# A change to a kernel

A Trainium2 kernel in raw Bass. Each change is traced through the code before it is run; then its result is given, and at the end why.

## The inputs

From the reference program:

~~~python
D_MODEL = 1024
BATCH = 1
SEQ = 1024
DEPTH = 1
N_MIXERS = 4
EPS = 1e-6
LN_EPS = 1e-5
CHUNK = 128
D_FF = 4 * D_MODEL
GM_WIDTH = 2 * D_MODEL
GM_GROUPS = 8
GM_GDIM = GM_WIDTH // GM_GROUPS
S5_WIDTH = D_MODEL
S5_GROUP = 16
S5_GROUPS = S5_WIDTH // S5_GROUP
S5_STATE = 64
S5_DT_MIN = 1e-3
S5_DT_MAX = 1e-1
RET_HEADS = max(4, D_MODEL // 256)
RET_DK = D_MODEL // RET_HEADS
RET_DV = 2 * RET_DK
RET_QD = RET_HEADS * RET_DK
RET_VD = RET_HEADS * RET_DV
ROPE_BASE = 10000.0
SC_WIDTH = D_MODEL
CONV_WIDTH = 3
kernel_name = "interleaved_hybrid_gmlp_s5_retnet_shortconv"
~~~

The reference program's inputs, by name, type and shape:

~~~text
x: float32 [1, 1024, 1024]
norm1_g: float32 [1, 1024]
norm2_g: float32 [1, 1024]
mlp_w1: float32 [1, 1024, 4096]
mlp_w2: float32 [1, 4096, 1024]
final_g: float32 [1024]
a_w_in: float32 [1, 1024, 4096]
a_ln_g: float32 [1, 2048]
a_ws: float32 [1, 8, 128, 128]
a_bs: float32 [1, 8, 128]
a_w_out: float32 [1, 2048, 1024]
b_w_in: float32 [0, 1024, 1024]
b_log_dt: float32 [0, 64]
b_a_re: float32 [0, 64, 64]
b_a_im: float32 [0, 64, 64]
b_b_re: float32 [0, 64, 64, 16]
b_b_im: float32 [0, 64, 64, 16]
b_c_re: float32 [0, 64, 16, 64]
b_c_im: float32 [0, 64, 16, 64]
b_d: float32 [0, 1024]
b_w_glu: float32 [0, 1024, 2048]
c_w_in: float32 [0, 1024, 6144]
c_gn_g: float32 [0, 2048]
c_w_out: float32 [0, 2048, 1024]
d_w_in: float32 [0, 1024, 3072]
d_conv_w: float32 [0, 3, 1, 1024]
d_w_out: float32 [0, 1024, 1024]
~~~

## The kernel

This version passes the check below. Parts that the changes do not touch are left out, as marked.

~~~python
from contextlib import ExitStack
import concourse.bass as bass
from concourse import mybir
F32 = mybir.dt.float32
F32R = mybir.dt.float32r
ALU = mybir.AluOpType
ACT = mybir.ActivationFunctionType
P = 128
T = 1024
D = 1024
W = 2 * D
F = 4 * D
GROUPS = 8
NB = 512
MT = T // P
KT = D // P
JT = W // P
BANKS = 8
QT = NB // P
WARM_UP = 4
EPS = 1e-6
LN_EPS = 1e-5
SINGLES = 8
DOUBLES = 3
SUMMED = [2, 3, 4, 5, 6, 7]
S_SINGLE = ["a11", "a12", "s2", "s1", "s3", "s4", "a22"]
S_DOUBLE = ["a11", "s1", "s2", "s4", "s3", "a12", "a22"]
COMBOS = ["a12", "s2", "s1", "s3", "s4", "a22"]
REGIONS = ["a11", "a12", "a22", "s2", "s3", "s4", "s1"]
OUT_ORDER = [0, 1, 2, 4, 3, 5, 6, 7]
READY = [(0, 1), (2, 4), (3, 5, 6), (7,)]
BLOCKS = ["c11", "c22", "c12", "c21"]
CHAIN_START = {0, 1, 3}
CHAIN_START_DOUBLE = {0, 1, 5}
def kind(n):
    return "v" if n < 2 else "u" if n < 4 else "hid"
def slot(n, pos):
    return 7 * n + pos + (7 if n >= 4 else 0)
def slot_double(d, pos):
    return 28 + pos if d == 0 else 63 + 7 * (d - 1) + pos
def unit(n, pos, k):
    return 4 * (7 * n + pos) + k + (56 if n >= 4 else 0)
def unit_double(d, pos, k):
    return (112 if d == 0 else 280 + 56 * (d - 1)) + 8 * pos + k
def done(u):
    return u + 2
def t_sum(n, i):
    return 4 * n + i + 1 + (8 if n >= 4 else 0)
def t_sum_double(d, i):
    return (16 if d == 0 else 40 + 8 * (d - 1)) + i + 1
def acted_count(n, blk, m):
    i = BLOCKS.index(blk)
    return (12 * n if n < 4 else 48 + 16 * (n - 4)) + 4 * i + m + 1
def relu_count(n, blk, m):
    return 12 * (n - 4) + 4 * BLOCKS.index(blk) + m + 1
def block_piece(n, blk, m):
    return 16 * n + 4 * BLOCKS.index(blk) + m + 1
def norm_count(n, blk, m):
    return 16 * (n - 2) + 4 * ["c11", "c12", "c22", "c21"].index(blk) + m + 1
def s_sum(n, i):
    return 4 * SUMMED.index(n) + (1 - i if n == 3 and i < 2 else i) + 1
def stored(s, n):
    return 16 * (SUMMED.index(n) + (0 if s in ("s1", "s2") and n > 3 else 1))
def places(n):
    odd = n in (1, 3, 4, 6)
    return {"b11": 2 if odd else 0, "b21": 3 if odd else 1, "b12": 0 if odd else 2, "b22": 1 if odd else 3}
def trunk(nc, x, norm1_g, norm2_g, mlp_w1, mlp_w2, final_g, a_w_in, a_ln_g, a_ws, a_bs, a_w_out, out):
# ... lines 68 to 74 left out
    with ExitStack() as ctx:
        def at(name, shape, offset, dt=F32):
            return nc.alloc_sbuf_tensor_at(name, shape, dt, offset=offset)
        def sem(name):
            return ctx.enter_context(nc.semaphore(name))
        BASE = 4224
        REGION = 16384
        HALF = 8192
# ... lines 83 to 87 left out
        def region(name):
            return BASE + REGION * REGIONS.index(name)
# ... lines 90 to 103 left out
        def view(offset, blocks):
            first = (offset - BASE) // 2048
            return memory[:, first:first + blocks, :]
# ... lines 107 to 128 left out
        def tiny(name, shape):
            size = 4
            for s in shape[1:]:
                size *= s
            t = at(name, shape, tiny_at[0])
            tiny_at[0] += (size + 31) // 32 * 32
            return t
# ... lines 136 to 158 left out
        ps = ctx.enter_context(nc.psum_tensor("banks", [P, BANKS, NB], F32))
        sums_dram = nc.dram_tensor("sums", [len(SUMMED), 7, P, QT * NB], F32).ap()
        v_dram = nc.dram_tensor("v_blocks", [2, 4, P, QT * NB], F32).ap()
        y_dram = nc.dram_tensor("y_blocks", [4, P, QT * NB], F32).ap()
        def sums_of(n, s):
            return sums_dram[SUMMED.index(n), REGIONS.index(s)].rearrange("p (k s) -> p k s", s=NB)
        def v_of(n, blk):
            return v_dram[n, BLOCKS.index(blk)].rearrange("p (k s) -> p k s", s=NB)
        def y_of(blk):
            return y_dram[BLOCKS.index(blk)].rearrange("p (k s) -> p k s", s=NB)
        def weight(n, b):
            kb, fb = int(b[1]) - 1, int(b[2]) - 1
            if n < 4:
                c = (W + D * n if n < 2 else D * (n - 2)) + NB * fb
                return w_in_v[:, 4 * kb:4 * kb + 4, c:c + NB]
            kb = 1 - kb
            c = D * (n - 4) + NB * fb
            return w1_v[:, 4 * kb:4 * kb + 4, c:c + NB]
        def weight_double(d, h, b):
            kb, fb = int(b[1]) - 1, int(b[2]) - 1
            source, first = (w_out_v, 8 * h) if d == 0 else (w2_v, 16 * (d - 1) + 8 * h)
            return source[:, first + 4 * kb:first + 4 * kb + 4, NB * fb:NB * (fb + 1)]
        def summed_of(d, h):
            return (2, 4, 6)[d] + h
# ... lines 183 to 238 left out
        def set_of(s):
            return range(4 * (s % 2), 4 * (s % 2) + 4)
        def chain_set(n):
            return set_of(slot(n, 0))
        def other_set(n):
            return set_of(slot(n, 1))
        def left_buffer(d, half):
            turn = half + (14 if d == 2 else 0)
            return turn % 3
        def left_index(d, half):
            b = left_buffer(d, half)
            if b == 2:
                return (region("a22") - BASE) // 2048
            return (q_at - BASE) // 2048 + 4 * ((0 if d == 0 else 2) + b)
        def right_index(pos):
            place = {0: "s2", 1: "s2", 2: "s1", 3: "s4", 4: "s3", 5: "s2", 6: "s1"}[pos]
            return (region(place) - BASE) // 2048
        def pair_entry(d, pos, k):
            return 4 if (d, pos, k) == (2, 6, 7) else (k + 2) % 4
        def left_first(d, pos, k):
            return left_buffer(d, 2 * pos + k // 4) == 2
        def pair_of(d, pos, k):
            i = left_index(d, 2 * pos + k // 4) + k % 4
            j = right_index(pos) + k
            i, j = min(i, j), max(i, j)
            return memory[:, i:j + 1:j - i, :]
        Y_FINAL = {"c12": 3, "c22": 4, "c11": 5, "c21": 6}
        def filled(eng, what, bank):
            eng.wait_ge(full[bank], fill[what, bank] + 1)
        def emptied(eng, what, bank):
            eng.wait_ge(drained[bank], fill[what, bank] + 1)
        def y_final(eng, blk):
            for bank in set_of(slot_double(0, Y_FINAL[blk])):
                emptied(eng, ("double", 0, Y_FINAL[blk]), bank)
        def combo_high_count(n, s):
            return (10 if n == 4 else 0) + 4 + COMBOS.index(s) + 1
        def combo_low_count(n, s):
            return (10 if n == 4 else 0) + 4 + COMBOS.index(s) + 1
        block = ctx.enter_context(nc.Block())
        @block.tensor
        def _(pe):
            def begin_fill(what, bank):
                fill[what, bank] = fills[bank]
                if fills[bank]:
                    pe.wait_ge(drained[bank], fills[bank])
                fills[bank] += 1
# ... lines 285 to 316 left out
            def double_unit(d, pos, k):
                pe.wait_ge(low_done, unit_double(d, pos, k) + 1)
                e = (k + 2) % 4
                left, right = (0, 1) if left_first(d, pos, k) else (1, 0)
                for m in range(4):
                    bank = set_of(slot_double(d, pos))[m]
                    if k == 0:
                        begin_fill(("double", d, pos), bank)
                    c = slice(m * P, (m + 1) * P)
                    products(bank, pair_high[e][:, left, c], pair_low[e][:, left, c],
                             pair_high[e][:, right, :], pair_low[e][:, right, :],
                             k == 0 and pos in CHAIN_START_DOUBLE, k == 7, m == 0)
            def last_units():
                for m in range(4):
                    bank = set_of(slot_double(2, 6))[m]
                    c = slice(m * P, (m + 1) * P)
                    for k in range(4, 8):
                        if m == 0:
                            pe.wait_ge(low_done, unit_double(2, 6, k) + 1)
                        e = pair_entry(2, 6, k)
                        left, right = (0, 1) if left_first(2, 6, k) else (1, 0)
                        products(bank, pair_high[e][:, left, c], pair_low[e][:, left, c],
                                 pair_high[e][:, right, :], pair_low[e][:, right, :], False, k == 7, m == 0)
            def mini(n, blk):
# ... lines 341 to 351 left out
            def warm(count):
                for _ in range(count):
                    nc.tensor.matmul(ps[:, 0, 0:P], ident[:, :], ident[:, :], start=True, stop=True)
# ... lines 355 to 433 left out
            double(0)
            for n in range(4, 8):
                single(n)
            double(1)
            double(2)
            last_units()
        @block.sync
        def _(sp):
            counts = {}
            def load(key, dst, src, signal, name):
                counts[name] = counts.get(name, 0) + 16
                landed[key] = (signal, counts[name])
                sp.dma_start(dst, src).then_inc(signal, 16)
            def load_weight(n, b):
                i = places(n)["b11" if b == "b21 again" else b]
                load((b, n), quarter[i][:, :, :], weight(n, b[0:3]), quarter_landed[i], f"quarter{i}")
            pair_place = {"b11": pair_b11, "b12": pair_b12, "b22": pair_b22, "b21": pair_b11}
            pair_sem = {"b11": "b11", "b12": "b12", "b22": "b22", "b21": "b11"}
            def load_pair(d, b):
                for h in range(2):
                    load((b, d, h), pair_place[b][:, 4 * h:4 * h + 4, :], weight_double(d, h, b),
                         pair_landed[pair_sem[b], h], f"pair_{pair_sem[b]}_{h}")
            def load_left(d, half):
                pos, h = half // 2, half % 2
                n = summed_of(d, h)
                s = S_DOUBLE[pos]
                b = left_buffer(d, half)
                dst = left3 if b == 2 else quarter[(0 if d == 0 else 2) + b]
                signal = left3_landed if b == 2 else quarter_landed[(0 if d == 0 else 2) + b]
                name = "left3" if b == 2 else f"quarter{(0 if d == 0 else 2) + b}"
                sp.wait_ge(sum_stored[s], stored(s, n))
                load(("left", d, half), dst[:, :, :], sums_of(n, s), signal, name)
            def left_freed(d, half):
                if half >= 3:
                    old = half - 3
                    sp.wait_ge(low_done, unit_double(d, old // 2, 4 * (old % 2) + 3) + 1)
                elif d == 2:
                    old = half + 11
                    sp.wait_ge(low_done, unit_double(1, old // 2, 4 * (old % 2) + 3) + 1)
                elif half == 2:
                    n = 3 if d == 0 else 7
                    filled(sp, ("product", n, 6), set_of(slot(n, 6))[3])
                else:
                    n = 3 if d == 0 else 7
                    sp.wait_ge(low_done, unit(n, 4 + half, 3) + 1)
            def store_sum(n, s, src):
                sp.dma_start(sums_of(n, s), src).then_inc(sum_stored[s], 16)
            def block_ready(n, blk):
                if kind(n) == "u":
                    sp.wait_ge(gated, block_piece(n - 2, blk, 3))
                elif kind(n) == "v" and blk == "c21":
                    for bank in chain_set(n):
                        emptied(sp, ("product", n, 6), bank)
                else:
                    sp.wait_ge(acted, acted_count(n, blk, 3))
            def store_block(n, blk):
                block_ready(n, blk)
                if kind(n) == "v":
                    sp.dma_start(v_of(n, blk), block_of[blk]).then_inc(v_stored[blk], 16)
                else:
                    store_sum(n, {"c11": "a11", "c22": "a22", "c12": "a12"}[blk], block_of[blk])
            def store_s(n, i):
                s, src = [("s3", spare[:, :, :]), ("s1", block_of["c21"]), ("s2", block_of["c22"]),
                          ("s4", block_of["c12"])][i]
                sp.wait_ge(s_summed, s_sum(n, i))
                store_sum(n, s, src)
            def load_v(n, blk):
                held = n - 2
                sp.wait_ge(v_stored[blk], 16 * (held + 1))
                if blk == "c12":
                    load(("v", n, blk), block_of["c21"], v_of(held, blk), v12_landed, "v12")
                else:
                    load(("v", n, blk), spare[:, :, :], v_of(held, blk), spare_landed, "spare")
            def previous_rest(n):
                if n >= 0 and kind(n) == "u":
                    store_block(n, "c22")
                    store_block(n, "c12")
                if n >= 0 and kind(n) == "v":
                    store_block(n, "c21")
            def single(n):
                prev = n - 1 if n != 4 else -1
                previous_rest(prev)
                if prev in SUMMED:
                    store_s(prev, 0)
                if prev in SUMMED:
                    store_s(prev, 1)
                    store_s(prev, 2)
                if kind(n) == "u":
                    if prev in SUMMED:
                        sp.wait_ge(sum_stored["s3"], 16 * (SUMMED.index(prev) + 1))
                    load_v(n, "c11")
                if prev in SUMMED:
                    store_s(prev, 3)
                if kind(n) == "u":
                    if prev in SUMMED:
                        sp.wait_ge(sum_stored["s1"], stored("s1", prev))
                    else:
                        sp.wait_ge(v_stored["c21"], 16 * (prev + 1))
                        sp.wait_ge(ln_counted, block_piece(prev, "c21", 3))
                    load_v(n, "c12")
                sp.wait_ge(low_done, unit(n, 3, 3) + 1)
                load_weight(n, "b21 again")
                if n in (3, 7):
                    filled(sp, ("product", n, 2), set_of(slot(n, 2))[3])
                    load_pair(0 if n == 3 else 1, "b11")
                if kind(n) == "v" or kind(n) == "hid":
                    store_block(n, "c11")
                if kind(n) == "u":
                    for bank in other_set(n):
                        filled(sp, ("mini", n, "c11"), bank)
                    load_v(n, "c22")
                    store_block(n, "c11")
                if n not in (3, 7):
                    sp.wait_ge(low_done, unit(n, 4, 3) + 1)
                    load_weight(n + 1, "b11")
                    sp.wait_ge(t_summed, t_sum(n, 3))
                    load_weight(n + 1, "b12")
                    sp.wait_ge(low_done, unit(n, 5, 3) + 1)
                    load_weight(n + 1, "b21")
                else:
                    d = 0 if n == 3 else 1
                    left_freed(d, 0)
                    load_left(d, 0)
                    filled(sp, ("product", n, 4), set_of(slot(n, 4))[3])
                    load_pair(d, "b12")
                    left_freed(d, 1)
                    load_left(d, 1)
                if kind(n) != "u":
                    store_block(n, "c22")
                if n not in (3, 7):
                    sp.wait_ge(low_done, unit(n, 6, 3) + 1)
                    load_weight(n + 1, "b22")
                else:
                    filled(sp, ("product", n, 5), set_of(slot(n, 5))[3])
                    load_pair(d, "b22")
                if kind(n) != "u":
                    store_block(n, "c12")
                if kind(n) == "u":
                    for bank in other_set(n):
                        filled(sp, ("mini", n, "c22"), bank)
                    load_v(n, "c21")
            def load_rows(d, blk):
                load(("rows", d, blk), block_of[blk],
                     {"c11": x_v[:, 0:4, 0:NB], "c12": x_v[:, 0:4, NB:], "c21": x_v[:, 4:8, 0:NB],
                      "c22": x_v[:, 4:8, NB:]}[blk] if d == 0 else y_of(blk), rows_landed[blk], f"rows_{blk}")
            def double(d):
                def left(half):
                    left_freed(d, half)
                    load_left(d, half)
                if d < 2:
                    n = 3 if d == 0 else 7
                    last = 16 * (SUMMED.index(n) + 1)
                    previous_rest(n)
                    left(2)
                    if d == 0:
                        left(4)
                    store_s(n, 0)
                    sp.wait_ge(sum_stored["a11"], last)
                    if d == 1:
                        sp.wait_ge(y_stored["c11"], 16)
                    load_rows(d, "c11")
                    if d == 1:
                        store_s(n, 1)
                        left(3)
                        left(4)
                    if d == 0:
                        for bank in chain_set(3):
                            filled(sp, ("mini", 3, "c21"), bank)
                        sp.dma_start(final_b[:, :], final_g.rearrange("(a d) -> a d", a=1).to_broadcast([P, D]))\
                          .then_inc(final_landed, 16)
                        sp.wait_ge(low_done, unit_double(0, 1, 7) + 1)
                        sp.wait_ge(t_summed, t_sum_double(0, 3))
                        load_pair(0, "b21")
                        left(6)
                    if d == 1:
                        store_s(n, 2)
                        left(5)
                        store_s(n, 3)
                    for blk, s in (("c22", "s2"), ("c21", "s1"), ("c12", "s4")):
                        if d == 0 and blk == "c12":
                            store_s(n, 3)
                        if d == 1 and blk == "c12":
                            left(6)
                        if d == 0 and blk != "c12":
                            sp.wait_ge(s_summed, s_sum(n, 2))
                        else:
                            sp.wait_ge(sum_stored[s], stored(s, n))
                        if d == 1:
                            sp.wait_ge(y_stored[blk], 16)
                        load_rows(d, blk)
                else:
                    left(2)
                    left(3)
                    left(4)
                    left(5)
                if d > 0:
                    sp.wait_ge(low_done, unit_double(d, 1, 7) + 1)
                    sp.wait_ge(t_summed, t_sum_double(d, 3))
                    load_pair(d, "b21")
                if d == 2:
                    left(6)
                if d == 0:
                    sp.wait_ge(t_summed, t_sum(3, 3))
                    load_weight(4, "b11")
                    sp.wait_ge(low_done, unit(3, 6, 3) + 1)
                    load_weight(4, "b21")
                for half in (7, 8):
                    left(half)
                if d == 1:
                    sp.wait_ge(low_done, unit_double(1, 3, 7) + 1)
                    sp.wait_ge(t_summed, t_sum_double(1, 5))
                    load_pair(2, "b22")
                for half in (9, 10):
                    left(half)
                if d == 1:
                    sp.wait_ge(low_done, unit_double(1, 4, 7) + 1)
                    load_pair(2, "b12")
                if d == 0:
                    y_final(sp, "c12")
                    sp.dma_start(y_of("c12"), block_of["c12"]).then_inc(y_stored["c12"], 16)
                for half in (11, 12):
                    left(half)
                if d == 1:
                    sp.wait_ge(low_done, unit_double(1, 5, 7) + 1)
                    load_pair(2, "b11")
                    left_freed(2, 0)
                    load_left(2, 0)
                left(13)
                if d == 1:
                    left_freed(2, 1)
                    load_left(2, 1)
                if d == 0:
                    y_final(sp, "c22")
                    sp.dma_start(y_of("c22"), block_of["c22"]).then_inc(y_stored["c22"], 16)
                    y_final(sp, "c11")
                    sp.dma_start(y_of("c11"), block_of["c11"]).then_inc(y_stored["c11"], 16)
                    sp.wait_ge(low_done, unit_double(0, 6, 3) + 1)
                    load_weight(4, "b12")
                    sp.wait_ge(low_done, unit_double(0, 6, 7) + 1)
                    load_weight(4, "b22")
                    y_final(sp, "c21")
                    sp.dma_start(y_of("c21"), block_of["c21"]).then_inc(y_stored["c21"], 16)
            for m in range(4):
                sp.dma_start(rows[:, m], x_v[:, m]).then_inc(x_landed[m], 16)
            sp.dma_start(quarter[0][:, 0:1, :], weight(0, "b11")[:, 0:1, :]).then_inc(first_landed, 16)
            load(("b11", 0), quarter[0][:, 1:4, :], weight(0, "b11")[:, 1:4, :], quarter_landed[0], "quarter0")
            for m in range(4, MT):
                sp.dma_start(rows[:, m], x_v[:, m]).then_inc(x_landed[m], 16)
            load_weight(0, "b21")
            load_weight(0, "b12")
            load_weight(0, "b22")
            sp.dma_start(ws_nat[:, :, :], ws_v).then_inc(ws_landed, 16)
            sp.dma_start(bias[:, :, :].rearrange("p g t -> p (g t)"),
                         a_bs.rearrange("a g t -> a (g t)").to_broadcast([P, GROUPS * P])).then_inc(bias_landed, 16)
            for n in range(4):
                single(n)
            double(0)
            for n in range(4, 8):
                single(n)
            double(1)
            double(2)
            for i, m in enumerate(OUT_ORDER[0:7]):
                sp.wait_ge(o_done, i + 1)
                sp.wait_ge(o_done_b, i + 1)
                sp.dma_start(out_v[:, m], rows[:, m]).then_inc(out_stored, 16)
            sp.wait_ge(o_done, MT)
            sp.dma_start(out_v[:, 7, 0:NB], rows[:, 7, 0:NB]).then_inc(out_stored, 16)
            sp.wait_ge(last_stored, 16)
            sp.wait_ge(out_stored, 16 * MT)
        @block.scalar
        def _(act):
            act.dma_start(gain_rows[0:KT, :], norm1_g.rearrange("a (k p) -> (a k) p", p=P)).then_inc(gains_landed, 16)
            act.dma_start(gain_rows[KT:2 * KT, :], norm2_g.rearrange("a (k p) -> (a k) p", p=P))\
               .then_inc(gains_landed, 16)
            act.dma_start(gain_rows[2 * KT:, :], a_ln_g.rearrange("a (k p) -> (a k) p", p=P)).then_inc(gains_landed, 16)
            def right_ready(n, pos):
                if pos in (0, 1, 5):
                    act.wait_ge(*landed[["b11", "b21", "", "", "", "b22"][pos], n])
                else:
                    act.wait_ge(t_summed, t_sum(n, {2: 1, 3: 0, 4: 2, 6: 3}[pos]))
            def right_place(n, pos):
                return quarter[places(n)[{0: "b11", 1: "b21", 2: "b21", 3: "b11", 4: "b12", 5: "b22", 6: "b21"}[pos]]]
            def split_high(n, pos, k):
                if pos == 7:
                    n, pos = n + 1, 0
                u = unit(n, pos, k)
                if u == 0:
                    act.wait_ge(first_landed, 16)
                else:
                    right_ready(n, pos)
                if n == 4 and pos == 0 and k < 2:
                    act.wait_ge(unit_begun, done(unit_double(0, 6, 6)))
                elif n == 4 and pos == 0:
                    filled(act, ("double", 0, 6), set_of(slot_double(0, 6))[3])
                elif u >= 4 and k < 3:
                    act.wait_ge(unit_begun, done(u - 4))
                elif u >= 4:
                    before = (n, pos - 1) if pos else (n - 1, 6)
                    filled(act, ("product", *before), set_of(slot(*before))[3])
                nc.scalar.activation(ring_high[k][:, :], right_place(n, pos)[:, k, :], ACT.Copy)\
                  .then_inc(high_done, 1)
            def split_pair_high(d, pos, k):
                if pos == 7:
                    d, pos = d + 1, 0
                u, h = unit_double(d, pos, k), k // 4
                if d == 0 and pos in (1, 2) and h == 1:
                    act.wait_ge(s_summed, s_sum(3, pos))
                else:
                    act.wait_ge(*landed["left", d, 2 * pos + h])
                if pos in (0, 3, 5):
                    act.wait_ge(*landed[["b11", "", "", "b22", "", "b21"][pos], d, h])
                else:
                    act.wait_ge(t_summed, t_sum_double(d, {1: 0, 2: 2, 4: 4, 6: 6}[pos] + h))
                j = 8 * pos + k
                last = 3 if d == 0 else 7
                if d < 2 and j < 2:
                    filled(act, ("product", last, 1), set_of(slot(last, 1))[3])
                elif d < 2 and j == 2:
                    act.wait_ge(unit_begun, done(u - 5))
                elif d < 2 and j == 3:
                    filled(act, ("product", last, 6), set_of(slot(last, 6))[3])
                elif (d, pos, k) == (2, 6, 7):
                    act.wait_ge(low_done, unit_double(2, 4, 7) + 1)
                elif k != 3:
                    act.wait_ge(unit_begun, done(u - 4))
                else:
                    before = (d, pos - 1) if pos else (d - 1, 6)
                    filled(act, ("double", *before), set_of(slot_double(*before))[3])
                nc.scalar.activation(pair_high[pair_entry(d, pos, k)][:, :, :], pair_of(d, pos, k), ACT.Copy)\
                  .then_inc(high_done, 1)
            def next_high(n, k):
                if n in (3, 7):
                    split_pair_high(0 if n == 3 else 1, 0, k)
                else:
                    split_high(n, 7, k)
            def evict_turned(n, blk, banks, steps=range(4)):
                dst = {"a11": raw_a11, "a12": raw_a12, "a21": raw_a21, "a22": raw_a22}[blk]
                kb = int(blk[2]) - 1
                if n == 4 and blk in ("a11", "a12"):
                    act.wait_ge(low_done, unit_double(0, 4 if blk == "a11" else 3, 7) + 1)
                for k in steps:
                    f = 4 * kb + k if n == 0 else 4 * (1 - kb) + k
                    gain = g1[:, f:f + 1] if n == 0 else g2[:, f:f + 1]
                    filled(act, ("turn", n, blk), banks[k])
                    nc.scalar.activation(dst[:, k, :], ps[:, banks[k], :], ACT.Copy, scale=gain)\
                      .then_inc(drained[banks[k]], 1)
            def first_high(k):
                filled(act, ("turn", 0, "a11"), 4 + k)
                nc.scalar.activation(high["a11"][:, k, :], ps[:, 4 + k, :], ACT.Copy, scale=g1[:, k:k + 1])\
                  .then_inc(combo_high, 1)
            def high_a11(n, banks):
                for k in range(4):
                    emptied(act, ("turn", n, "a11"), banks[k])
                    nc.scalar.activation(high["a11"][:, k, :], raw_a11[:, k, :], ACT.Copy).then_inc(combo_high, 1)
            def high_combo(n, s):
                if s == "a12":
                    for bank in set_of(1 if n == 0 else slot_double(0, 5)):
                        emptied(act, ("turn", n, s), bank)
                    if n == 4:
                        act.wait_ge(unit_begun, done(unit_double(0, 6, 5)))
                elif s == "a22":
                    for bank in set_of(1 if n == 0 else slot(4, 1)):
                        emptied(act, ("turn", n, s), bank)
                else:
                    act.wait_ge(combo_sum, (4 if n == 4 else 0) + {"s3": 3, "s2": 2, "s1": 3, "s4": 4}[s])
                nc.scalar.activation(high[s][:, :, :], raw_of[s][:, :, :], ACT.Copy).then_inc(combo_high, 1)
            def snap(n, i):
                pos, blk = [(0, "c11"), (2, "c12"), (3, "c22")][i]
                banks = set_of(slot(n, pos))
                if n in (1, 2):
                    act.wait_ge(v_stored[blk], 16 * n)
                    act.wait_ge(ln_counted, block_piece(n - 1, blk, 3))
                elif n == 4:
                    act.wait_ge(y_stored[blk], 16)
                elif n > 2:
                    act.wait_ge(s_summed, s_sum(n - 1, 0))
                    act.wait_ge(sum_stored[["a11", "s4", "s2"][i]], stored(["a11", "s4", "s2"][i], n - 1))
                for m in range(4):
                    filled(act, ("product", n, pos), banks[m])
                    nc.scalar.activation(block_of[blk][:, m, :], ps[:, banks[m], :], ACT.Copy)\
                      .then_inc(drained[banks[m]], 1)
            def finished(n, blk, m):
                pos = {"c11": 1, "c22": 4, "c12": 5, "c21": 6}[blk]
                bank = set_of(slot(n, pos))[m]
                if blk == "c21":
                    filled(act, ("product", n, pos), bank)
                    return ps[:, bank, :]
                emptied(act, ("product", n, pos), bank)
                return block_of[blk][:, m, :]
# ... lines 823 to 851 left out
            def normalise(n, blk):
                tb = int(blk[1]) - 1
                held = block_of["c21"] if blk == "c12" else spare
                act.wait_ge(*landed["v", n, blk])
                act.wait_ge(ln_step, MT + 3)
                for m in range(4):
                    c = slice(4 * tb + m, 4 * tb + m + 1)
                    nc.scalar.activation(held[:, m, :], held[:, m, :], ACT.Identity, bias=ln_shift[:, c],
                                         scale=ln_rstd[:, c]).then_inc(normed, 1)
            def square_rows(d, blk, sums, signal, steps=range(4)):
                tb, fb = int(blk[1]) - 1, int(blk[2]) - 1
                pos = Y_FINAL[blk]
                if blk == "c12":
                    act.wait_ge(sum_stored["s3"], 32 if d == 0 else 16 * len(SUMMED))
                for m in steps:
                    emptied(act, ("double", d, pos), set_of(slot_double(d, pos))[m])
                    nc.scalar.activation(spare[:, m, :], block_of[blk][:, m, :], ACT.Square,
                                         accum_out=sums[:, fb, 4 * tb + m:4 * tb + m + 1]).then_inc(signal, 1)
# ... lines 870 to 985 left out
            def square_x(m):
                act.wait_ge(x_landed[m], 16)
                nc.scalar.activation((junk_a if m < 4 else junk_b)[:, m % 4, :], rows[:, m, :], ACT.Square,
                                     accum_out=x_sq[:, m:m + 1]).then_inc(x_squared, 1)
            def root_x(m):
                act.wait_ge(x_squared, m + 1)
                nc.scalar.activation(x_rms[:, m:m + 1], x_sq[:, m:m + 1], ACT.Sqrt, bias=eps[:, :], scale=1.0 / D)\
                  .then_inc(x_rooted, 1)
# ... lines 994 to 1016 left out
            def finish_b(m):
                act.wait_ge(o_multiplied, m + 1)
                act.wait_ge(o_step, 3 if m < 4 else m)
                nc.scalar.activation(rows[:, m, NB:], rows[:, m, NB:], ACT.Copy, scale=o_rstd[:, m:m + 1])\
                  .then_inc(o_done_b, 1)
# ... lines 1022 to 1033 left out
        def _(dve):
            def scale_x(m):
                c = slice(m, m + 1)
                dve.wait_ge(x_rooted, m + 1)
                nc.vector.reciprocal(x_rstd[:, c], x_rms[:, c]).then_inc(x_inverted, 1)
                dve.wait_ge(x_inverted, m + 1)
                nc.vector.tensor_scalar(rows[:, m, 0:NB], rows[:, m, 0:NB], x_rstd[:, c], None, ALU.mult)\
                  .then_inc(x_scaled, 1)
            def right_place(n, pos):
                return quarter[places(n)[{0: "b11", 1: "b21", 2: "b21", 3: "b11", 4: "b12", 5: "b22", 6: "b21"}[pos]]]
            def split_low(n, pos, k):
                if pos == 7:
                    n, pos = n + 1, 0
                dve.wait_ge(high_done, unit(n, pos, k) + 1)
                nc.vector.tensor_tensor(ring_low[k][:, :], right_place(n, pos)[:, k, :],
                                        ring_high[k][:, :].bitcast(F32), ALU.subtract).then_inc(low_done, 1)
            def split_pair_low(d, pos, k):
                if pos == 7:
                    d, pos = d + 1, 0
                e = pair_entry(d, pos, k)
                dve.wait_ge(high_done, unit_double(d, pos, k) + 1)
                nc.vector.tensor_tensor(pair_low[e][:, :, :], pair_of(d, pos, k), pair_high[e][:, :, :].bitcast(F32),
                                        ALU.subtract).then_inc(low_done, 1)
            def next_low(n, k):
                if n in (3, 7):
                    split_pair_low(0 if n == 3 else 1, 0, k)
                else:
                    split_low(n, 7, k)
# ... lines 1062 to 1080 left out
            def sum_t_double(d, i, h):
                c = slice(4 * h, 4 * h + 4)
                if i == 0:
                    dve.wait_ge(*landed["b11", d, h])
                    dve.wait_ge(*landed["b12", d, h])
                    dve.wait_ge(low_done, unit_double(d, 0, 4 * h + 3) + 1)
                    args = pair_b11[:, c], pair_b12[:, c], pair_b11[:, c]
                elif i == 1:
                    dve.wait_ge(*landed["b22", d, h])
                    dve.wait_ge(t_summed, t_sum_double(d, h))
                    args = pair_t2[:, c], pair_b22[:, c], pair_b11[:, c]
                elif i == 2:
                    dve.wait_ge(t_summed, t_sum_double(d, h))
                    args = pair_b12[:, c], pair_b22[:, c], pair_b12[:, c]
                else:
                    dve.wait_ge(*landed["b21", d, h])
                    dve.wait_ge(low_done, unit_double(d, 2, 4 * h + 3) + 1)
                    args = pair_t2[:, c], pair_b11[:, c], pair_t2[:, c]
                nc.vector.tensor_tensor(*args, ALU.subtract).then_inc(t_summed, 1)
            def first_low(k):
                dve.wait_ge(combo_high, k + 1)
                nc.vector.scalar_tensor_tensor(out=low["a11"][:, k, :], in0=ps[:, 4 + k, :], scalar=g1[:, k:k + 1],
                                               in1=high["a11"][:, k, :].bitcast(F32), op0=ALU.mult, op1=ALU.subtract)\
                  .then_inc(combo_low, 1)
            def evict_turned(blk, k):
                dst, f = (raw_a11, k) if blk == "a11" else (raw_a12, 4 + k)
                filled(dve, ("turn", 0, blk), 4 + k)
                if blk == "a11":
                    dve.wait_ge(combo_low, k + 1)
                nc.vector.tensor_scalar(dst[:, k, :], ps[:, 4 + k, :], g1[:, f:f + 1], None, ALU.mult)\
                  .then_inc(drained[4 + k], 1)
            def low_a11(n, k):
                dve.wait_ge(combo_high, (10 if n == 4 else 0) + k + 1)
                nc.vector.tensor_tensor(low["a11"][:, k, :], raw_a11[:, k, :], high["a11"][:, k, :].bitcast(F32),
                                        ALU.subtract).then_inc(combo_low, 1)
            def low_combo(n, s):
                dve.wait_ge(combo_high, combo_high_count(n, s))
                nc.vector.tensor_tensor(low[s][:, :, :], raw_of[s][:, :, :], high[s][:, :, :].bitcast(F32),
                                        ALU.subtract).then_inc(combo_low, 1)
# ... lines 1120 to 1151 left out
            ADD_TO = ["c11", "c22", "c12", "c12", "c22", "c11", "c21"]
# ... lines 1153 to 1205 left out
            def gate(n, blk):
# ... lines 1207 to 1213 left out
                gate_product(n, blk, 3)
            def sum_s(n, i):
                last = SUMMED.index(n)
                c = block_of
                if i == 0:
                    if kind(n) == "u":
                        dve.wait_ge(gated, block_piece(n - 2, "c21", 3))
                    else:
                        dve.wait_ge(acted, acted_count(n, "c21", 3))
                    if last:
                        dve.wait_ge(sum_stored["s3"], 16 * last)
                    args = spare[:, :, :], c["c11"], c["c21"], ALU.subtract
                elif i == 1 and n == 3:
                    dve.wait_ge(gated, block_piece(1, "c21", 3))
                    dve.wait_ge(low_done, unit_double(0, 0, 3) + 1)
                    args = quarter[0][:, :, :], c["c21"], c["c22"], ALU.add
                elif i == 1:
                    args = c["c21"], c["c21"], c["c22"], ALU.add
                elif i == 2 and n == 3:
                    dve.wait_ge(low_done, unit_double(0, 1, 3) + 1)
                    dve.wait_ge(s_summed, s_sum(n, 0))
                    args = left3[:, :, :], c["c22"], spare[:, :, :], ALU.subtract
                elif i == 2:
                    dve.wait_ge(sum_stored["a22"], 16 * (last + 1))
                    dve.wait_ge(s_summed, s_sum(n, 0))
                    args = c["c22"], c["c22"], spare[:, :, :], ALU.subtract
                else:
                    dve.wait_ge(sum_stored["a12"], 16 * (last + 1))
                    dve.wait_ge(s_summed, s_sum(n, 2))
                    s2 = left3[:, :, :] if n == 3 else c["c22"]
                    args = c["c12"], c["c12"], s2, ALU.subtract
                nc.vector.tensor_tensor(*args).then_inc(s_summed, 1)
            def single(n):
                prev = n - 1 if n not in (0, 4) else -1
                summed = prev in SUMMED
                if n == 0:
                    low_combo(0, "a12")
                    sum_t(0, 0)
                    split_low(0, 1, 0)
                    split_low(0, 1, 1)
                    sum_combo(0, "s3")
                    split_low(0, 1, 2)
                    sum_combo(0, "s2")
                    split_low(0, 1, 3)
                elif n == 4:
                    add_rows(0, 6)
                    low_combo(4, "a12")
                    sum_t(4, 0)
                    split_low(4, 1, 0)
                    split_low(4, 1, 1)
                    sum_combo(4, "s2")
                    split_low(4, 1, 2)
                    split_low(4, 1, 3)
                else:
                    split_low(n, 1, 0)
                    sum_t(n, 0)
                    split_low(n, 1, 1)
                    if kind(prev) == "u":
                        gate(prev, "c21")
                    split_low(n, 1, 2)
                    split_low(n, 1, 3)
                sum_t(n, 1)
                split_low(n, 2, 0)
                if n in (0, 4):
                    low_combo(n, "s2")
                if summed:
                    sum_s(prev, 0)
                split_low(n, 2, 1)
                if n in (0, 4):
                    sum_combo(n, "s1")
                if summed:
                    sum_s(prev, 1)
                split_low(n, 2, 2)
                if summed:
                    sum_s(prev, 2)
                split_low(n, 2, 3)
                if n in (1, 2):
                    count_v(prev, "c21")
                if n == 2:
                    dve.wait_ge(ln_counted, 32)
                    for m in range(MT):
                        nc.vector.bn_aggr(ln_mv[:, m, :], ln_stats[:, m, :, :].rearrange("p a b -> p (a b)"))\
                          .then_inc(ln_step, 1)
                    dve.wait_ge(ln_step, MT)
                    nc.vector.tensor_scalar(ln_ve[:, :], ln_mv[:, :, 1], LN_EPS, None, ALU.add).then_inc(ln_step, 1)
                    dve.wait_ge(ln_rooted, 1)
                    nc.vector.reciprocal(ln_rstd[:, :], ln_std[:, :]).then_inc(ln_step, 1)
                    dve.wait_ge(ln_step, MT + 2)
                    nc.vector.scalar_tensor_tensor(out=ln_shift[:, :], in0=ln_mv[:, :, 0], scalar=-1.0,
                                                   in1=ln_rstd[:, :], op0=ALU.mult, op1=ALU.mult).then_inc(ln_step, 1)
                add_block(n, "c11")
                split_low(n, 3, 0)
                if n in (0, 4):
                    low_combo(n, "s1")
                split_low(n, 3, 1)
                if summed:
                    sum_s(prev, 3)
                split_low(n, 3, 2)
                sum_t(n, 2)
                split_low(n, 3, 3)
                if n == 1:
                    for i in range(2):
                        bank = other_set(1)[2 + i]
                        filled(dve, "ws", bank)
                        nc.vector.tensor_copy(ws_t[:, 4 * i:4 * i + 4, :],
                                              ps[:, bank, :].rearrange("p (g s) -> p g s", s=P))\
                          .then_inc(drained[bank], 1)
                if n == 2:
                    dve.wait_ge(bias_landed, 16)
                split_low(n, 4, 0)
                split_low(n, 4, 1)
                if n in (0, 4):
                    low_combo(n, "s3")
                    sum_combo(n, "s4")
                if n < 2:
                    count_v(n, "c11")
                split_low(n, 4, 2)
                split_low(n, 4, 3)
                split_low(n, 5, 0)
                split_low(n, 5, 1)
                if n in (0, 4):
                    low_combo(n, "s4")
                if kind(n) == "u":
                    gate(n, "c11")
                sum_t(n, 3)
                split_low(n, 5, 2)
                if kind(n) == "u":
                    for kept in (2, 3):
                        for bank in set_of(slot(n, kept)):
                            emptied(dve, ("product", n, kept), bank)
                    nc.vector.tensor_tensor(block_of["c12"], block_of["c12"], block_of["c22"], ALU.add)\
                      .then_inc(p5_added, 1)
                split_low(n, 5, 3)
                add_block(n, "c22")
                split_low(n, 6, 0)
                if n in (0, 4):
                    low_combo(n, "a22")
                split_low(n, 6, 1)
                split_low(n, 6, 2)
                split_low(n, 6, 3)
                add_block(n, "c12")
                next_low(n, 0)
                if n < 2:
                    count_v(n, "c22")
                next_low(n, 1)
                if kind(n) == "u":
                    gate(n, "c22")
                next_low(n, 2)
                if kind(n) == "u":
                    gate(n, "c12")
                next_low(n, 3)
                if n < 2:
                    count_v(n, "c12")
            def double(d):
                last = {0: 3, 1: 7}.get(d)
                if d == 0:
                    sum_t_double(d, 0, 0)
                    split_pair_low(d, 0, 4)
                    split_pair_low(d, 0, 5)
                    split_pair_low(d, 0, 6)
                    gate(3, "c21")
                    split_pair_low(d, 0, 7)
                    split_pair_low(d, 1, 0)
                    split_pair_low(d, 1, 1)
                    sum_t_double(d, 0, 1)
                    sum_s(3, 1)
                    split_pair_low(d, 1, 2)
                    split_pair_low(d, 1, 3)
                    sum_s(3, 0)
                elif d == 1:
                    sum_t_double(d, 0, 0)
                    split_pair_low(d, 0, 4)
                    sum_s(7, 0)
                    split_pair_low(d, 0, 5)
                    sum_s(7, 1)
                    split_pair_low(d, 0, 6)
                    split_pair_low(d, 0, 7)
                    sum_t_double(d, 0, 1)
                    split_pair_low(d, 1, 0)
                    split_pair_low(d, 1, 1)
                    sum_s(7, 2)
                    split_pair_low(d, 1, 2)
                    split_pair_low(d, 1, 3)
                    sum_s(7, 3)
                else:
                    add_rows(1, 6)
                    sum_t_double(d, 0, 0)
                    for k in range(4, 8):
                        split_pair_low(d, 0, k)
                    sum_t_double(d, 0, 1)
                    for k in range(4):
                        split_pair_low(d, 1, k)
                for pos in range(1, 7):
                    if d == 1 and pos == 1:
                        dve.wait_ge(y_squared, 16)
                        nc.vector.tensor_scalar(y_ms_a[:, :], y_sq[:, 1, :], 1.0 / D, EPS, ALU.mult, ALU.add)\
                          .then_inc(y_step, 1)
                        dve.wait_ge(y_step, 1)
                        nc.vector.scalar_tensor_tensor(out=y_ms[:, :], in0=y_sq[:, 0, :], scalar=1.0 / D,
                                                       in1=y_ms_a[:, :], op0=ALU.mult, op1=ALU.add).then_inc(y_step, 1)
                        dve.wait_ge(y_step, 2)
                        nc.vector.reciprocal(y_r2[:, :], y_ms[:, :]).then_inc(y_step, 1)
                        dve.wait_ge(y_step, 3)
                    late = d == 0 and pos < 3
                    if not late:
                        add_rows(d, pos - 1)
                    for k in range(4, 8):
                        split_pair_low(d, pos, k)
                        if d == 0 and pos == 1:
                            if k in (5, 6):
                                sum_t_double(0, 1, k - 5)
                        elif k < 6 and pos in (1, 2, 4):
                            sum_t_double(d, {1: 1, 2: 2, 4: 3}[pos], k - 4)
                        if (d, pos, k) == (0, 2, 5):
                            sum_s(3, 3)
                        if d == 0 and pos == 5:
                            low_a11(4, k - 4)
                        if d == 2 and pos == 6 and k == 5:
                            dve.wait_ge(o_squared, 8)
                            nc.vector.tensor_scalar(o_ms_a[:, :], o_sq[:, 1, :], 1.0 / D, EPS, ALU.mult, ALU.add)\
                              .then_inc(o_step, 1)
                            dve.wait_ge(final_landed, 16)
                    if late:
                        add_rows(d, pos - 1)
                    if pos == 6 and d == 0:
                        sum_combo(4, "s3")
                    for k in range(4):
                        if pos < 6 or d == 1:
                            split_pair_low(d, pos + 1, k)
                            if (d, pos, k) == (0, 1, 1):
                                sum_s(3, 2)
                        elif d == 0:
                            split_low(3, 7, k)
            def finish_first():
                dve.wait_ge(o_squared, 12)
                dve.wait_ge(o_step, 1)
                nc.vector.scalar_tensor_tensor(out=o_ms[:, :], in0=o_sq[:, 0, 0:4], scalar=1.0 / D,
                                               in1=o_ms_a[:, 0:4], op0=ALU.mult, op1=ALU.add).then_inc(o_step, 1)
                add_rows(2, 6, [0])
                dve.wait_ge(o_rooted, 1)
                nc.vector.reciprocal(o_rstd[:, 0:4], o_rms[:, 0:4]).then_inc(o_step, 1)
                dve.wait_ge(o_step, 3)
            def finish_a(m):
                nc.vector.scalar_tensor_tensor(out=rows[:, m, 0:NB], in0=rows[:, m, 0:NB], scalar=o_rstd[:, m:m + 1],
                                               in1=final_b[:, 0:NB], op0=ALU.mult, op1=ALU.mult).then_inc(o_done, 1)
            scale_x(0)
            filled(dve, "gains", 7)
            nc.vector.tensor_copy(gains[:, :], ps[:, 7, 0:2 * KT + JT]).then_inc(drained[7], 1)
            for m in range(1, 4):
                scale_x(m)
            emptied(dve, "gains", 7)
            split_low(0, 0, 0)
            first_low(0)
            first_low(1)
            evict_turned("a11", 0)
            split_low(0, 0, 1)
            first_low(2)
            evict_turned("a11", 1)
            evict_turned("a11", 2)
            first_low(3)
            evict_turned("a11", 3)
            split_low(0, 0, 2)
            scale_x(4)
            scale_x(5)
            evict_turned("a12", 0)
            evict_turned("a12", 1)
            scale_x(6)
            scale_x(7)
            split_low(0, 0, 3)
            for n in range(4):
                single(n)
            double(0)
            for n in range(4, 8):
                single(n)
            double(1)
            double(2)
            finish_first()
            for i, m in enumerate((4, 5, 6, 7)):
                for ready in READY[i][0:2] if i < 3 else ():
                    finish_a(ready)
                dve.wait_ge(o_rooted, m - 2)
                nc.vector.reciprocal(o_rstd[:, m:m + 1], o_rms[:, m:m + 1]).then_inc(o_step, 1)
                if i < 3:
                    add_rows(2, 6, [i + 1])
                dve.wait_ge(o_step, m)
                if i > 1:
                    finish_a(m)
        @block.gpsimd
        def _(pool):
            def scale_x_b(m):
                pool.wait_ge(x_inverted, m + 1)
                nc.gpsimd.tensor_scalar(rows[:, m, NB:], rows[:, m, NB:], x_rstd[:, m:m + 1], None, ALU.mult)\
                  .then_inc(x_scaled_b, 1)
            nc.gpsimd.memset(ident[:, :], 0.0).then_inc(ident_zero, 1)
            pool.wait_ge(ident_zero, 1)
            nc.gpsimd.affine_select(out=ident[:, :], in_=ident[:, :], compare_op=ALU.not_equal, fill=1.0,
                                    base=0, pattern=[[-1, P]], channel_multiplier=1).then_inc(ident_done, 1)
            nc.gpsimd.memset(eps[:, :], EPS).then_inc(eps_set, 1)
            for m in range(MT - 2):
                scale_x_b(m)
            pool.wait_ge(ws_landed, 16)
            nc.gpsimd.affine_select(out=ws_nat[:, :, :], in_=ws_nat[:, :, :], compare_op=ALU.is_ge, fill=0.0, base=0,
                                    pattern=[[0, GROUPS], [-1, P]], channel_multiplier=1).then_inc(ws_masked, 1)
            pool.wait_ge(final_landed, 16)
            for m in range(MT):
                pool.wait_ge(o_squared, m + 1)
                nc.gpsimd.tensor_tensor(rows[:, m, NB:], rows[:, m, NB:], final_b[:, NB:], ALU.mult)\
                  .then_inc(o_multiplied, 1)
_INS = ["x", "norm1_g", "norm2_g", "mlp_w1", "mlp_w2", "final_g", "a_w_in", "a_ln_g", "a_ws", "a_bs", "a_w_out"]
def kernel(**inputs):
    import numpy as _np
    import concourse.bacc as _bacc
    from concourse import mybir as _mybir
    from concourse.bass_utils import run_bass_kernel_spmd as _run
    nc = _bacc.Bacc("TRN2", target_bir_lowering=False, num_devices=1, dynamic_dma_scratch_size=4096)
    arrays, args = {}, []
    for name in _INS:
        a = _np.ascontiguousarray(inputs[name])
        arrays[f"in_{name}_dram"] = a
        args.append(nc.dram_tensor(f"in_{name}_dram", a.shape, _mybir.dt.from_np(a.dtype), kind="ExternalInput").ap())
    args.append(nc.dram_tensor("out_0_dram", (1, T, D), F32, kind="ExternalOutput").ap())
    trunk(nc, *args)
    r = _run(nc, [arrays], core_ids=[0])
    return r.results[0]["out_0_dram"]
~~~

## The check

Each version is built for the chip and then run in the instruction-level simulator with its race detector on. The run must end, and the outputs must be finite and agree with the reference within bounds. A version can fail by a data race, a semaphore race, a deadlock, NaN or inf, wrong values, a read of memory that it has not written, or a refusal by the build. The simulator fills memory that was never written with NaN and refuses most reads of bytes that still belong to an earlier tile.

## Change 1, to the kernel above

~~~diff
--- before.py
+++ after.py
@@ -611,6 +611,7 @@
                         store_s(n, 3)
                     for blk, s in (("c22", "s2"), ("c21", "s1"), ("c12", "s4")):
                         if d == 0 and blk == "c12":
+                            left(7)
                             store_s(n, 3)
                         if d == 1 and blk == "c12":
                             left(6)
@@ -637,8 +638,9 @@
                     load_weight(4, "b11")
                     sp.wait_ge(low_done, unit(3, 6, 3) + 1)
                     load_weight(4, "b21")
-                for half in (7, 8):
-                    left(half)
+                if d > 0:
+                    left(7)
+                left(8)
                 if d == 1:
                     sp.wait_ge(low_done, unit_double(1, 3, 7) + 1)
                     sp.wait_ge(t_summed, t_sum_double(1, 5))
~~~

### Trace

1. The diff, in order.
 - Hunk 1, sync queue, `double(d)`: in the `for blk, s in (("c22", "s2"), ("c21", "s1"), ("c12", "s4"))` loop, for `d == 0` and `blk == "c12"`, a `left(7)` is put before `store_s(n, 3)`. It touches `low_done`, `sum_stored`, one `quarter` buffer with its `quarter_landed` semaphore, and `sums_dram`.
 - Hunk 2, same function: `for half in (7, 8): left(half)` becomes `if d > 0: left(7)` and then `left(8)`. For `d` of 1 and 2 the sequence is the old one; for `d == 0` only half 8 stays there.

2. Hunk 1, first wait. `left(7)` calls `left_freed(0, 7)`. As half >= 3, `old = 4`, and the wait is `low_done >= unit_double(0, 2, 3) + 1` = 112 + 16 + 3 + 1 = 132. Can the vector engine reach 132? The unit is `split_pair_low(0, 2, 3)`, in the trip `pos == 1` of the loop in its `double(0)`. Its left operand is half 4, loaded by `left(4)` near the top of the sync `double(0)`, ahead of the new line. `load_pair(0, "b21")` and `left(6)` are ahead too. Half 5 is not loaded from DRAM: `split_pair_high` for `pos` in (1, 2) and `h == 1` waits on `s_summed`. Nothing printed makes this first wait depend on a later sync instruction, so it closes as reachable on those lines.

3. Hunk 1, the buffer. `left_buffer(0, 7)` = 7 % 3 = 1, so `dst = quarter[1]`, as for half 4. The reader of half 4 ends at low unit `(0, 2, 3)`, which is the one waited for. As an overwrite, the move closes on that wait.

4. Hunk 1, second wait. `load_left(0, 7)`: `pos, h` = 3, 1; `n = summed_of(0, 1)` = 3; `s = S_DOUBLE[3]` = "s4". It issues `sp.wait_ge(sum_stored[s], stored(s, n))`. With `SUMMED.index(3)` = 1 and "s4" not in ("s1", "s2"), `stored("s4", 3)` = 16 * (1 + 1) = 32. So the sync queue needs two completed stores of s4, those of n = 2 and n = 3.

5. Which lines raise `sum_stored["s4"]`? `store_sum` does `.then_inc(sum_stored[s], 16)`. `store_block` maps only to a11, a22 and a12. `store_s` with `i == 3` names ("s4", `block_of["c12"]`). Its calls before this point: in `single(n)`, `store_s(prev, 3)` under `prev in SUMMED`. For n = 0, 1, 2 `prev` is -1, 0, 1, none in `SUMMED`; for n = 3 `prev` is 2, giving 16. Then `double(0)` would issue `store_s(3, 3)`, giving 32.

6. Where does that store stand now? On the line directly after `left(7)`, in the same sync program. Could the sequencer pass the wait and issue the store first? The Trainium skill, in its DMA page, says that semaphore waits happen on the issuing sequencer before dispatch; the DMA engines themselves do not wait. The wait precedes the store in this one instruction stream, so `sum_stored["s4"]` stays at 16 while the sync program waits for 32.

7. Could another engine supply the missing 16? The printed scalar queue has only gain loads as DMAs, and the printed vector and pool code has none on this semaphore. Some scalar lines are left out, but the version before the change waits for exactly 32 after its own `store_s(3, 3)`, and `stored` counts one 16 per n; a further increment would make that count meet the wait before its store had landed. The count is thus resolved as one store per n.

8. Consequences. `load_rows(0, "c12")`, the `left(8)` load and the rest never issue. The scalar engine later waits on `landed["left", 0, 7]` in `split_pair_high(0, 3, 4)`, and vector and tensor stop too. `landed` bookkeeping is still defined at build, as the key is recorded when `load` is called.

9. Hunk 2. For `d == 0` the halves that `double(0)` loads into `quarter1` still run 4, 7, 10, 13, so the landed values keep their order. Nothing new arises there.

10. Weighing. The buffer reuse and the counts hold. The self-wait of steps 4 to 6 happens on every schedule: the sync queue waits for the completion of a store it issues only afterwards. The forecast is a deadlock in `double(0)`.

Verdict before the run: it deadlocks (chance of passing: 2 in 100).

### Result

The version deadlocked.

~~~text
DeadlockException: Deadlock detected!
simulate(): machine quiescent with 48 timeline(s) still parked — deadlock:
  core 0 I-10681: parked on SemWait { wait: SyncWait { sync_type: semaphore, id: 191, ant_name: Some("o_squared"), wait_mode: sem_ge_imm, wait_value: Some(1), wait_reg: None }, receive_overhead_ns: 35 }
  core 0 I-2378: parked on SemWait { wait: SyncWait { sync_type: semaphore, id: 164, ant_name: Some("low_done"), wait_mode: sem_ge_imm, wait_value: Some(141), wait_reg: None }, receive_overhead_ns: 29 }
[cut]
~~~

## Trying a fix

Step 6 found this fault. The wait for `low_done` at 141 fits `unit_double(0, 3, 4) + 1`, the first unit on half 7; pool's `o_squared` wait at 1 is downstream. The listing is cut. `left(7)` must follow `store_s(n, 3)`, still ahead of the c12 rows.

~~~diff
--- before.py
+++ after.py
@@ -612,6 +612,6 @@
                     for blk, s in (("c22", "s2"), ("c21", "s1"), ("c12", "s4")):
                         if d == 0 and blk == "c12":
+                            store_s(n, 3)
                             left(7)
-                            store_s(n, 3)
                         if d == 1 and blk == "c12":
                             left(6)
~~~

The store of s4 is now issued before the wait for 32. It needs `sum_s(3, 3)`, which follows low unit (0, 2, 5), number 134, and needs nothing from half 7. By then `low_done` has passed 132, so `quarter[1]` is free. Half 7 still precedes `load_rows(0, "c12")` and the weights of n = 4, none of which reaches `quarter1` before half 10, so its counts hold. A hidden ordering fault in left-out lines is the remaining risk, and a small one. Chance of passing: 95 in 100.

The patched version passed the check.

The run confirms that with the store ahead of the wait the program ends and its outputs agree; the patched version was not run on a chip. The forecast's "number 134" counts from one: `unit_double(0, 2, 5)` is 133, and `low_done` reads 134 once that unit is done. The patch cures the fault, and half 7 still loads ahead of the c12 rows; nothing that could work is given up. Hunk 2 was not tested alone.

## Why change 1 failed

The deciding rule is code order within one queue, with the Trainium skill's DMA page: semaphore waits happen on the issuing sequencer before dispatch. In the first kernel `left(7)` stood after the whole `blk` loop, so `store_s(3, 3)` was issued first, and the `c12` trip also waited for 32 after it. A chip would hang as well; not run.

The trace in hindsight. Steps 4 to 6 decided it, and they hold: the wait for 32, the 16 available, and the store placed behind the wait. Recounted, 132 in step 2 and `quarter[1]` in step 3 hold too. Step 7 rested partly on left-out scalar lines, supported by the first kernel's own wait for 32. The patched version passed with only the order of the two calls changed, which bears this out.

To carry over. When an instruction is moved earlier in one queue's program together with its waits, find the increments that each wait needs. Those that come from the same queue must be issued ahead of the wait, and those that come from other engines must not depend on anything that this queue issues only after it.
